# A change to a kernel

A Trainium2 kernel in raw Bass. Each change is traced through the code before it is run; then its result is given, and at the end why.

## The inputs

From the reference program:

~~~python
D_MODEL = 1024
BATCH = 1
SEQ = 512
DEPTH = 1
MIX_WIDTH = D_MODEL
HEAD_DIM = 64
N_HEADS = (MIX_WIDTH // 2) // HEAD_DIM
N_KV_HEADS = 2
ATTN_WIDTH = N_HEADS * HEAD_DIM
KV_WIDTH = N_KV_HEADS * HEAD_DIM
CONV_CH = MIX_WIDTH - ATTN_WIDTH
CONV_GROUPS = CONV_CH // HEAD_DIM
CONV_W = 31
IN_WIDTH = ATTN_WIDTH + 2 * KV_WIDTH + 2 * CONV_CH
Q_BLOCK = 128
GRID_W = 64
ROPE_THETA = 10000.0
ROPE_AXIS_DIM = HEAD_DIM // 2
N_KEYS = 128
N_EXPERTS = N_KEYS * N_KEYS
PEER_HEADS = 8
PEER_DQ = 256
PEER_TOPK = 16
TOKEN_CHUNK = 128
EPS = 1e-6
NORM_EPS = 1e-6
RWKV_HEAD = 64
RWKV_HEADS = D_MODEL // RWKV_HEAD
RWKV_DIM = RWKV_HEADS * RWKV_HEAD
DECAY_LORA = 64
ICLR_LORA = 64
GATE_LORA = 160
GN_EPS = 64e-5
RWKV_SPLIT = (RWKV_DIM, RWKV_DIM, RWKV_DIM, DECAY_LORA, ICLR_LORA, GATE_LORA)
RWKV_COLS = sum(RWKV_SPLIT)
NSA_HEAD = 64
NSA_HEADS = D_MODEL // NSA_HEAD
NSA_GROUPS = 4
NSA_HPG = NSA_HEADS // NSA_GROUPS
NSA_KV = NSA_GROUPS * NSA_HEAD
CMP_BLOCK = 32
SLC_BLOCK = 64
def setup_inputs(seed=0):
    out = dict(first_inputs(seed))
    for name, value in second_inputs(seed + 1).items():
        if name != "x":
            out[name + "_2"] = value
    return out
def setup_inputs(seed=0):
    import zlib
    import numpy as np
    out = dict(_drawn_inputs(seed))
    spreads = {}
    factors = {'q_norm_g': 7.224,
     'k_norm_g': 7.859,
     'conv_ln_b': 3.293,
     'rwkv_ln_b_2': 3.805,
     'cmp_pos_k_2': 8.0,
     'ffn_conv_b_2': 3.555}
    for name, (base, spread) in spreads.items():
        noise = np.random.default_rng([zlib.crc32(name.encode()), seed]).standard_normal(out[name].shape)
        drawn = base * np.exp(spread * noise) if base else spread * noise
        out[name] = __import__('jax').numpy.asarray(drawn.astype(out[name].dtype))
    for name, factor in factors.items():
        out[name] = (out[name] * factor).astype(out[name].dtype)
    return out
~~~

## The kernel

This version passes the check below. Parts that the changes do not touch are left out, as marked.

~~~python
import math
from contextlib import ExitStack
import numpy as np
import concourse.bass as bass
from concourse import mybir
F32 = mybir.dt.float32
BF16 = mybir.dt.bfloat16
U32 = mybir.dt.uint32
ALU = mybir.AluOpType
ACT = mybir.ActivationFunctionType
AX = mybir.AxisListType.X
P = 128
D = 1024
S = 512
NT = S // P
KD = D // P
EPS = 1e-6
HD = 64
NH, NKV = 8, 2
ATT = NH * HD
QKV = ATT + 2 * NKV * HD
CONV_CH = 512
KC = CONV_CH // P
TAPS = 31
# ... lines 25 to 28 left out
GROUP = 4
# ... lines 30 to 33 left out
DT = S - P
TCH = 32
RW_COLS = 3360
# ... lines 37 to 43 left out
NEG = -1e30
# ... lines 45 to 49 left out
COLUMN_AT = {}
_at = 0
for _name, _length in COLUMN_VECTORS:
    COLUMN_AT[_name] = _at
    _at += -(-_length // P)
CONV_AT = _at
# ... lines 56 to 68 left out
class Core:
    def __init__(self, nc, dram, ctx):
        self.nc, self.dram, self.ctx = nc, dram, ctx
        self.ps = ctx.enter_context(nc.psum_tensor("banks", [P, 8, 512], F32))
        self.sems = []
        self.kept_sems = []
    def sb(self, name, shape, dt=F32):
        return self.ctx.enter_context(self.nc.sbuf_tensor(name, shape, dt))
# ... lines 77 to 90 left out
    k.cols = k.sb("cols", [P, N_COLUMNS])
# ... lines 92 to 99 left out
    k.ones1 = k.sb("one_a_row", [P, 1])
# ... lines 101 to 128 left out
        rows, cols = self.quarters[q], slice(0, self.run.width)
# ... lines 130 to 132 left out
        rows, cols = self.quarters[q], slice(0, self.run.width)
# ... lines 134 to 141 left out
class TileNorm:
    def __init__(self, k, ctx, name, gain, banks, xn, first=None):
        def sb(part, shape):
            return ctx.enter_context(k.nc.sbuf_tensor(f"{name}_{part}", shape, F32))
        self.k, self.gain, self.banks, self.xn = k, gain, banks, xn
        self.first = first
# ... lines 148 to 167 left out
    def scale(self, dve, t):
# ... lines 169 to 173 left out
        for h in range(2):
            half = slice(h * 512, (h + 1) * 512)
# ... lines 176 to 187 left out
        bank = self.k.ps[:, self.banks(t, h), :].rearrange("p (c t) -> p c t", t=P)
# ... lines 189 to 201 left out
class BankNorm:
    def __init__(self, k, ctx, name, gain, bank, tmp, junk):
        def sb(part, shape):
            return ctx.enter_context(k.nc.sbuf_tensor(f"{name}_{part}", shape, F32))
        self.k, self.gain, self.bank, self.tmp, self.junk = k, gain, bank, tmp, junk
# ... lines 207 to 236 left out
        for h, half in enumerate(halves):
# ... lines 238 to 241 left out
        for h, half in enumerate(halves):
# ... lines 243 to 251 left out
        self.before, self.enter = before, enter
        self.rows = rows or (lambda local: KD)
        self.sums = sums or (lambda local: (0, True, True))
def stream_product(k, name, runs, slots, first=None, lead=None, tail=None, along=None, beside=None, zeroed=None,
                   split=None, landing=None, later=None):
    nc, ps = k.nc, k.ps
    own = first is None or landing is not None
    if first is None:
        first = landing or First(k, name, runs[0], slots[0])
# ... lines 261 to 474 left out
class PostBetween:
# ... lines 476 to 503 left out
    def vector(self, dve, progress, take):
        post, norm = self.post, self.norm
        def own(t):
# ... lines 507 to 560 left out
        self.k, self.norm, self.first = k, norm, first
# ... lines 562 to 605 left out
        norm, first = self.norm, self.first
# ... lines 607 to 638 left out
NQK = NH + NKV
class MixIn:
    def __init__(self, k, ctx, qkv, ag):
        def sb(name, shape):
            return ctx.enter_context(k.nc.sbuf_tensor(name, shape, F32))
        self.k, self.qkv, self.ag = k, qkv, ag
# ... lines 645 to 680 left out
    def rotate_or_gate(self, dve, c, j, bank):
# ... lines 682 to 685 left out
        t, qkv, st, sq, rope, rot = j, self.qkv, self.st, self.sq, self.rope, self.rot
# ... lines 687 to 694 left out
        for half in range(2):
# ... lines 696 to 707 left out
TENSOR_TILES = 2
DIAG_RING = 4
def mix_heads_and_conv(k, mix, ahead):
    nc, ps = k.nc, k.ps
    qkv, rot, hp, glu_done, rotated = mix.qkv, mix.rot, mix.hp, mix.glu_done, mix.rotated
    with ExitStack() as stage:
        def sb(name, shape, dt=F32):
            return stage.enter_context(nc.sbuf_tensor(name, shape, dt))
        qT = sb("q_columns", [P, 4, S])
        kT = sb("k_columns", [P, 2, S])
        negmax = sb("att_negmax", [P, NT, NH])
        rowsum = sb("att_rowsum", [P, NT, NH])
# ... lines 720 to 723 left out
        vh = sb("att_v_hi", [P, NT, NKV * HD], BF16)
# ... lines 725 to 733 left out
        tap_hi = sb("conv_w_hi", [P, TENSOR_TILES * TAPS], BF16)
        tap_lo = sb("conv_w_lo", [P, TENSOR_TILES * TAPS])
        diag = sb("conv_diagonals", [P, DIAG_RING, 2, TENSOR_TILES, P], BF16)
        taps = k.cols[:, CONV_AT:CONV_AT + TENSOR_TILES * TAPS]
        glu_high = k.sem("conv_glu_high")
# ... lines 739 to 742 left out
        qk_turned = k.sem("qk_turned")
        qk_kept = k.sem("qk_kept")
        scored = k.sem("att_scored")
# ... lines 746 to 750 left out
        v_high = k.sem("att_v_high")
# ... lines 752 to 767 left out
        with nc.Block() as block:
# ... lines 769 to 790 left out
            def _(dve):
# ... lines 792 to 805 left out
                def over_sums(t):
                    dve.wait_ge(summed, NH * (t + 1))
                    link(dve.reciprocal(inv[:, t, :], rowsum[:, t, :]))
# ... lines 809 to 811 left out
                def keep_low(u):
# ... lines 813 to 815 left out
                    dve.tensor_tensor(probTl[:, u % 2], ps[:, 2 + u % 2, :].rearrange("p (s t) -> p s t", t=P),
                                      probTh[:, u % 2], ALU.subtract).then_inc(p_low, 1)
                dve.wait_ge(glu_high, 2)
                dve.tensor_tensor(tap_lo[:], taps, tap_hi[:], ALU.subtract).then_inc(glu_low, 1)
                dve.tensor_tensor(glu[1][:], hp[:, 0:TENSOR_TILES], glu[0][:], ALU.subtract).then_inc(glu_low, 1)
                dve.wait_ge(v_high, 1)
                dve.tensor_tensor(vl[:], qkv[:, :, NQK * HD:], vh[:], ALU.subtract).then_inc(v_low, 1)
                for u, (t, h) in enumerate(units):
                    dve.wait_ge(scored, u + 1)
                    dve.tensor_reduce(negmax[:, t, h:h + 1], ps[:, u % 2, :], AX, ALU.max, negate=True).then_inc(maxed, 1)
                    if u < TAPS:
# ... lines 827 to 834 left out
                for c in range(4):
                    dve.wait_ge(att_hi, c + 1)
                    dve.tensor_tensor(k.xl[:, c, :], ps[:, c, :], k.xh[:, c, :], ALU.subtract).then_inc(att_lo, 1)
# ... lines 838 to 845 left out
                for t in range(NT):
                    dve.tensor_scalar(cv[:, t, :], ps[:, 4 + t, :], mv[:, t, 0:1], ln[:, 2, t:t + 1],
                                      ALU.subtract, ALU.mult).then_inc(conv_scaled, 1)
                for c in range(KC):
                    dve.wait_ge(conv_act, 2 * c + 2)
# ... lines 851 to 861 stand in the diff
                    if u >= 2:
                        act.wait_ge(p_turned, u - 1)
                    act.activation(prob[:, u % 2, :], ps[:, u % 2, :], ACT.Exp, bias=negmax[:, t, h:h + 1],
                                   accum_out=rowsum[:, t, h:h + 1]).then_inc(expd, 1)
# ... lines 866 to 870 left out
                def diagonals(i):
                    if i >= TAPS:
                        return
                    if i == 0:
                        act.wait_ge(glu_low, 1)
                    if i >= DIAG_RING:
                        act.wait_ge(diag_used, i - DIAG_RING + 1)
                    for j in range(TENSOR_TILES):
# ... lines 879 to 890 stand in the diff
                        exponent(u + 1)
                    keep(u)
                    diagonals(u + DIAG_RING - 1)
                    if 8 <= u < 8 + QS:
                        ahead.high(act, u - 8)
                    if u == TAPS:
                        act.wait_ge(diag_used, TAPS)
                        for j in range(TENSOR_TILES):
                            act.activation(cv[:, j, :], ps[:, 4 + j, :], ACT.Identity, bias=k.col("conv_b", j)).then_inc(tiles_kept, 1)
# ... lines 900 to 904 left out
                for c in range(KC):
                    act.wait_ge(conv_back, c + 1)
                    act.activation(silu[:, c, :], ps[:, c, :], ACT.Silu, bias=k.col("conv_ln_b", c),
                                   scale=k.col("conv_ln_g", c)).then_inc(conv_act, 1)
# ... lines 909 to 911 left out
            def _(pe):
                for t in range(NT):
                    pe.wait_ge(rotated, t + 1)
                    for c in range(6):
                        last = pe.transpose(ps[:, c, t * P:(t + 1) * P], rot[:, t, c * P:(c + 1) * P], k.ident[:])
# ... lines 917 to 923 stand in the diff
                    pe.matmul(ps[:, u % 2, :], qT[lo:lo + HD, h // 2, t * P:(t + 1) * P],
                              kT[lo:lo + HD, h // 4, :], start=True, stop=True).then_inc(scored, 1)
                def turn(u):
# ... lines 927 to 932 left out
                def weigh(u):
# ... lines 934 to 940 left out
                    for s in range(NT):
                        for n, (p, v) in enumerate(((probTh, vh), (probTh, vl), (probTl, vh))):
                            last = pe.matmul(ps[:, 6 + t % 2, h * HD:(h + 1) * HD], p[:, u % 2, s, :],
                                             v[:, s, v0:v0 + HD], start=(s == 0 and n == 0), stop=(s == NT - 1 and n == 2))
# ... lines 945 to 950 stand in the diff
                        for n, (w, x) in enumerate(((0, 0), (0, 1), (1, 0))):
# ... lines 952 to 963 stand in the diff
                weigh(NU - 1)
                pe.wait_ge(normed, NT)
                for c in range(4):
# ... lines 967 to 970 left out
                pe.wait_ge(conv_done, (KC - 1 - TENSOR_TILES) * TAPS)
                pe.wait_ge(conv_last_done, TAPS)
# ... lines 973 to 985 left out
class EarlyColumns:
    def __init__(self, k, ctx, rows):
        def sb(name, shape, dt=F32):
            return ctx.enter_context(k.nc.sbuf_tensor(name, shape, dt))
# ... lines 990 to 1015 left out
    def low(self, eng, i):
# ... lines 1017 to 1020 left out
        eng.tensor_tensor(self.ul[:, n], self.u_raw[:, i % 4], self.uh[:, n], ALU.subtract).then_inc(self.u_lo, 1)
# ... lines 1022 to 1053 left out
def pick_experts(k, pq, sel, rows, early):
    nc, ps = k.nc, k.ps
    NHH = 2 * PH
    with ExitStack() as stage:
        def sb(name, shape, dt=F32):
            return stage.enter_context(nc.sbuf_tensor(name, shape, dt))
# ... lines 1060 to 1091 left out
        with nc.Block() as block:
# ... lines 1093 to 1129 left out
            def _(act):
# ... lines 1131 to 1141 left out
                for t in range(NT):
                    for n in range(PER_TILE):
# ... lines 1144 to 1147 left out
                        if n == PER_TILE - 3:
                            act.wait_ge(shifted, t + 1)
                            act.activation(ex[:, t % 2], top[:], ACT.Exp).then_inc(expd, 1)
# ... lines 1151 to 1248 left out
class ExpertRows:
    def __init__(self, k, ctx):
        def sb(name, shape, dt=F32):
            return ctx.enter_context(k.nc.sbuf_tensor(name, shape, dt))
# ... lines 1253 to 1257 left out
        self.first = sb("first_tile_normed", [P, D])
        self.index = sb("first_tile_rows", [P, 2, PH * TOPK], U32)
# ... lines 1260 to 1273 left out
def spread_gates(k, sel, rows, early):
    nc, ps = k.nc, k.ps
# ... lines 1276 to 1284 left out
    with ExitStack() as stage:
# ... lines 1286 to 1288 left out
        first = stage.enter_context(nc.sbuf_tensor("one_hot_first", [P, 2, NB // TI, NKEYS, TI], BF16))
        second = stage.enter_context(nc.sbuf_tensor("one_hot_second", [P, 2, NB // TI, NKEYS, TI], BF16))
# ... lines 1291 to 1388 left out
def sum_pieces(d):
    at0, end, out = d * DT, (d + 1) * DT, []
    while at0 < end:
        stop = min(end, (at0 // 512 + 1) * 512)
        out.append((at0 // 512, at0 % 512, at0 - d * DT, stop - at0))
        at0 = stop
    return out
def run_experts(k, rows):
    nc, ps = k.nc, k.ps
    NG = NKEYS // GROUP
    SCORE_BANK = 6
    with ExitStack() as stage:
        def sb(name, shape, dt=F32):
            return stage.enter_context(nc.sbuf_tensor(name, shape, dt))
# ... lines 1403 to 1406 left out
        vh = sb("v_hi", [P, GROUP, D], BF16)
# ... lines 1408 to 1442 left out
        with nc.Block() as block:
# ... lines 1444 to 1486 left out
            def _(act):
# ... lines 1488 to 1490 left out
                def v_high(g, j):
# ... lines 1492 to 1609 left out
class AfterExperts:
    def __init__(self, k, ctx, norm, first, xn):
        def sb(name, shape):
            return ctx.enter_context(k.nc.sbuf_tensor(name, shape, F32))
        self.k, self.norm, self.first, self.junk = k, norm, first, xn
# ... lines 1615 to 1627 left out
    def add(self, dve, t):
        for h in range(2):
            n = 2 * (t - 1) + h
            half = slice(h * 512, (h + 1) * 512)
# ... lines 1632 to 1645 left out
    def scale(self, dve, t):
# ... lines 1647 to 1685 left out
        norm, first = self.norm, self.first
# ... lines 1687 to 1740 left out
class GateParts:
    RAW = 3
    def __init__(self, k, ctx, count):
        def sb(name, shape, dt=F32):
            return ctx.enter_context(k.nc.sbuf_tensor(name, shape, dt))
# ... lines 1746 to 1754 left out
    def load(self, sp, p):
        if p >= self.RAW:
            sp.wait_ge(self.w_low, p - self.RAW + 1)
        c, half = divmod(p, 2)
        first = RW_COLS + NSA_COLS + half * D + c * P
# ... lines 1760 to 1765 left out
    def low(self, pool, p):
        pool.wait_ge(self.w_high, p + 1)
        pool.tensor_tensor(self.parts[:, p % 2, 1], self.raw[:, p % self.RAW], self.parts[:, p % 2, 0],
                           ALU.subtract).then_inc(self.w_low, 1)
# ... lines 1770 to 1779 left out
def block_one(k):
    nc = k.nc
    with ExitStack() as stage:
        qkv = stage.enter_context(nc.sbuf_tensor("qkv_tokens", [P, NT, QKV], F32))
# ... lines 1784 to 1833 left out
E_HALF = math.exp(-0.5)
RZ = -(-RW_COLS // P)
# ... lines 1836 to 1839 left out
def rwkv_names():
# ... lines 1841 to 1847 left out
    return {
        "first": {
            "scalar": ["kk", "kk2", "swj", "rate", "kp", "root", "-", "factors", "dec1", "dec2", "dec0"],
            "vector": ["-", "clamped", "inverted", "wide", "unit", "-", "sums", "rated", "bt", "at"],
            "tensor": ["decay_in", "rate_in", "norm", "spread"],
            "gpsimd": ["kp", "rk", "ones_rk", "kt"],
        },
        "rest": {
            "scalar": ["gate", "tok0", "tok1", "tok2"],
            "vector": ["bonus", "factors"] + halves,
# ... lines 1858 to 1881 left out
class RwkvSteps:
    def __init__(self, eng, engine, sems):
        self.eng, self.engine, self.sems = eng, engine, sems
# ... lines 1885 to 1887 left out
    def done(self, part, ins, name="-", hold=False):
# ... lines 1889 to 1892 left out
        if hold:
            self.eng.wait_ge(self.sems[part, self.engine], len(names) * self.tile[part] + self.n[part])
    def wait(self, part, engine, j, name):
        if j >= 0:
            names = RW_NAMES[part][engine]
            self.eng.wait_ge(self.sems[part, engine], len(names) * j + names.index(name) + 1)
# ... lines 1899 to 1904 stand in the diff
    return [p for p in range(2 * KD) if before < NM * (p + 1) <= before + DENSE_AT[slot]]
def branches_finished(slot):
    before = sum(LAST_PASSES[:slot])
    return [2 * KD + q for q in range(KD) if before < NM * (q + 1) <= before + LAST_PASSES[slot]]
class RwkvTables:
    def __init__(self, k, ctx):
        def sb(name, shape, dt=F32):
            return ctx.enter_context(k.nc.sbuf_tensor(name, shape, dt))
# ... lines 1913 to 1922 left out
def rwkv_heads(k, low_z, oh, ol, tables, shared, nsa_out, ahead, gates_kept):
    nc, ps = k.nc, k.ps
    NCH = S // P
    M = 2 * NCH
    HALF = P // 2
    BETWEEN, CHAIN, SMALL, GATES = 0, 6, 7, 5
    with ExitStack() as stage:
        def sb(name, shape, dt=F32):
            return stage.enter_context(nc.sbuf_tensor(name, shape, dt))
        ones_h, tri, pair = tables.ones_h, tables.tri, tables.pair
        ones = sb("scan_ones", [P, P])
# ... lines 1934 to 1938 left out
        swj, ratej, kk, kp, kk2, cs, cr, rk = [shared[:, n, :] for n in range(8)]
        dec0, dec1, dec2 = cr, swj, cs
        x_room = k.x[:].rearrange("p t d -> p (t d)")
        bt = sb("b_dec", [P, S])
# ... lines 1943 to 1968 left out
        early_raw = sb("branch_w_raw", [P, KD, P])
        raws = [early_raw[:], in_masked[:, 0], in_masked[:, 1]]
        def by_chunk(t):
# ... lines 1972 to 1977 stand in the diff
            return 2 * slot
        def bank_x(h, slot):
            return 1 + 2 * h + (1 - slot)
# ... lines 1981 to 2016 left out
        with nc.Block() as block:
# ... lines 2018 to 2086 left out
            def _(pool):
# ... lines 2088 to 2102 left out
                def keys(j):
                    steps.begin("first", j)
                    pool.wait_ge(z_landed[j % 2], 48 * (j // 2 + 1))
                    steps.wait("first", "scalar", j, "kp")
                    steps.done("first", pool.tensor_tensor(kp, kp, z2[:, j % 2, 1, :], ALU.mult), "kp", hold=True)
                    steps.wait("rest", "tensor", j - 1, "bonus")
                    steps.done("first", pool.tensor_tensor(rk, z2[:, j % 2, 0, :], kp, ALU.mult), "rk")
                    if j == 0:
                        pool.wait_ge(loaded, 64)
                    steps.done("first", pool.tensor_scalar(ones_rk[:], ones_h[:], vec("rwkv_r_k_2", j), None, ALU.mult), "ones_rk")
                def decayed_keys(j):
                    steps.wait("first", "scalar", j, "dec2")
                    steps.wait("rest", "tensor", j - 1, "gram2")
                    steps.done("first", pool.tensor_tensor(kt[:], kp, dec2, ALU.mult), "kt")
                def decayed_receptance(i):
                    steps.begin("rest", i)
                    steps.wait("first", "scalar", i, "dec0")
# ... lines 2120 to 2124 left out
                def branch_low(q):
                    pool.wait_ge(w_high, q + 1)
                    pool.tensor_tensor(parts[:, (2 * KD + q) % 3, 1], raws[q % 3], parts[:, (2 * KD + q) % 3, 0],
                                       ALU.subtract).then_inc(w_low, 1)
# ... lines 2129 to 2153 left out
            def _(dve):
# ... lines 2155 to 2161 left out
                def first(*a, **kw):
                    steps.done("first", *a, **kw)
# ... lines 2164 to 2168 left out
                    steps.done("finish", *a, **kw)
                def scan(j):
                    steps.begin("first", j)
# ... lines 2172 to 2178 stand in the diff
                    first(dve.tensor_scalar(nrm[:, 1, :], nrm[:, 0, :], 1e-12, None, ALU.max), "clamped", hold=True)
                    first(dve.reciprocal(nrm[:, 1, :], nrm[:, 1, :]), "inverted", hold=True)
                    first(dve.tensor_copy(wide[:].rearrange("p c h e -> p (c h) e"),
                                          nrm[:, 1, :].unsqueeze(2).to_broadcast([P, M, HD])), "wide")
                def unit_keys_and_sums(j):
                    steps.wait("first", "tensor", j, "spread")
                    first(dve.tensor_tensor(kk, kk, ps[:, SMALL, :], ALU.mult), "unit", hold=True)
                    steps.wait("rest", "gpsimd", j - 1, "rt")
# ... lines 2187 to 2200 stand in the diff
                    first(dve.tensor_tensor(at2[:, j % 2, :], kk, dec1, ALU.mult), "at")
                def bonus(j):
                    steps.begin("rest", j)
                    steps.wait("rest", "tensor", j, "bonus")
                    dve.wait_ge(z_landed[j % 2], 48 * (j // 2 + 1))
                    rest(dve.tensor_tensor(bon3[:, j % 3, :], ps[:, SMALL, :], z2[:, j % 2, 2, :], ALU.mult), "bonus")
                def factors(j):
                    steps.wait("first", "scalar", j, "factors")
                    fac = fac3[:, j % 3]
                    rest(dve.tensor_tensor(fac[:, 2, 0:NCH], fac[:, 0, 0:NCH], fac[:, 1, 1:NCH + 1], ALU.mult), "factors")
                def gram(j, g):
# ... lines 2212 to 2215 left out
                    for h, bank in ((1, BETWEEN), (0, SMALL)):
                        rest(dve.copy_predicated(G2[j % 2][:, g, h * NCH:(h + 1) * NCH], mask, by_chunk(ps[:, bank, :])),
                             f"gram{g}{'ab'[h]}")
                def low_of_gram(i):
                    steps.begin("invert", i)
                    for h in range(2):
                        steps.wait("invert", "scalar", i, f"lt{h}")
                        invert(dve.tensor_tensor(LT[:, h, 1], by_chunk(ps[:, bank_xt(h, i % 2), :]), LT[:, h, 0], ALU.subtract),
                               f"lt{h}", hold=h == 1)
# ... lines 2225 to 2241 left out
                def first_low(i):
                    for h in range(2):
                        steps.wait("invert", "scalar", i, f"x0{h}")
                        invert(dve.tensor_tensor(W3[:, h, 1, 1], by_chunk(ps[:, bank_x(h, i % 2), :]), W3[:, h, 0, 1], ALU.subtract),
# ... lines 2246 to 2259 left out
                def chain(j, part):
# ... lines 2261 to 2266 left out
                    if what == 2 and c + 1 < NCH:
                        steps.wait("chain", "tensor", j, f"y{c}")
                        fac = fac3[:, j % 3, 2]
                        if c >= 1:
                            steps.wait("chain", "scalar", j, f"decayed{c}")
                        for h in range(2):
                            own = slice(h * HD, (h + 1) * HD)
                            new, sums = st[own, (c + 1) % 2, own], ps[own, CHAIN, 2 * P + h * HD:2 * P + (h + 1) * HD]
# ... lines 2275 to 2296 left out
                def affine(j):
                    steps.wait("finish", "tensor", j, "y_turned")
                    steps.wait("finish", "scalar", j - 1, "out_hi")
                    end(dve.tensor_scalar(o[:], ps[:, SMALL, :], vec("rwkv_ln_w_2", j), vec("rwkv_ln_b_2", j), ALU.mult, ALU.add),
                        hold=True)
# ... lines 2302 to 2383 left out
                def normed_chunk(c):
# ... lines 2385 to 2392 left out
                    end_last(dve.tensor_tensor(yc8[:, two], y8[:, two], gn[:, 1, two].unsqueeze(2).to_broadcast([P, 2, HD]), ALU.subtract),
                             f"centred{c}")
                    steps.wait("last", "scalar", 0, f"squares{c}")
                    end_last(dve.tensor_reduce(gn[:, 2, two], ysq[:].rearrange("p c (h e) -> p (c h) e", e=HD)[:, two], AX, ALU.add),
                             hold=True)
                    end_last(dve.tensor_scalar(gn[:, 3, two], gn[:, 2, two], 1.0 / HD, GN_EPS, ALU.mult, ALU.add), f"variance{c}")
                    steps.wait("last", "scalar", 0, f"gn_root{c}")
                    end_last(dve.reciprocal(gn[:, 5, two], gn[:, 4, two]), hold=True)
                    end_last(dve.tensor_tensor(yc8[:, two], yc8[:, two], gn[:, 5, two].unsqueeze(2).to_broadcast([P, 2, HD]), ALU.mult),
                             f"normed{c}")
                def out_chunk(c):
# ... lines 2404 to 2407 left out
                    end_last(dve.tensor_scalar(o[:, cols], ps[:, SMALL, cols], vec("rwkv_ln_w_2", j), vec("rwkv_ln_b_2", j), ALU.mult, ALU.add),
                             hold=True)
                    end_last(dve.tensor_tensor(o[:, cols], o[:, cols], bon3[:, j % 3, cols], ALU.add), hold=True)
# ... lines 2411 to 2414 left out
                    end_last(dve.tensor_tensor(ol[:, j, cols], o[:, cols], oh[:, j, cols], ALU.subtract), f"out_lo{c}", hold=c == NCH - 1)
# ... lines 2416 to 2425 left out
            def _(act):
                steps = RwkvSteps(act, "scalar", sems)
                act.wait_ge(low_landed, 16 * (RZ - 3 * KD))
                act.activation(low_z[0:64, 0, :], low_z[0:64, 0, :], ACT.Tanh)
                act.activation(low_z[:, 1, :], low_z[:, 1, :], ACT.Sigmoid)
                act.activation(low_z[0:32, 2, :], low_z[0:32, 2, :], ACT.Sigmoid).then_inc(squashed, 1)
                def first(*a):
                    steps.done("first", *a)
# ... lines 2434 to 2437 left out
                def keys(j):
                    steps.begin("first", j)
                    act.wait_ge(z_landed[j % 2], 48 * (j // 2 + 1))
                    steps.wait("first", "vector", j - 1, "at")
                    first(act.activation(kk, z2[:, j % 2, 1, :], ACT.Copy, scale=vec("rwkv_k_k_2", j)), "kk")
# ... lines 2443 to 2456 stand in the diff
                    first(act.activation(nrm[:, 0, :], ps[:, SMALL, 0:M], ACT.Sqrt), "root")
                def factors(j):
# ... lines 2459 to 2471 stand in the diff
                    steps.wait("finish", "vector", j - 3, "out")
                    rest(act.copy(gate3[:, j % 3, :], ps[:, SMALL, :]), "gate")
                def tokens(j, m):
                    steps.wait("rest", "tensor", j, f"turned{m}")
                    steps.wait("chain", "tensor", j - 2, f"y{NCH - 1}")
                    rest(act.copy(tok2[:, j % 2, m], by_chunk(ps[:, SMALL, :])), f"tok{m}")
                def high_of_gram(i):
                    steps.begin("invert", i)
                    for h in range(2):
                        steps.wait("invert", "tensor", i, f"lt{h}")
                        invert(act.copy(LT[:, h, 0], by_chunk(ps[:, bank_xt(h, i % 2), :])), f"lt{h}")
                def first_high(i):
                    for h in range(2):
                        steps.wait("invert", "tensor", i, f"x0{h}")
                        invert(act.copy(W3[:, h, 0, 1], by_chunk(ps[:, bank_x(h, i % 2), :])), f"x0{h}")
# ... lines 2487 to 2499 left out
                def chain(j, part):
# ... lines 2501 to 2509 left out
                    if what == 2:
                        if c + 1 < NCH:
                            steps.wait("chain", "vector", j, f"state{c + 1}")
                        if 1 <= c + 1 < NCH - 1:
                            steps.done("chain", act.activation(std[:], st[:, (c + 1) % 2, :], ACT.Copy,
                                                               scale=fac3[:, j % 3, 2, c + 1:c + 2]), f"decayed{c + 1}")
# ... lines 2516 to 2639 left out
                def first(*a):
                    steps.done("first", *a)
# ... lines 2642 to 2917 left out
class RwkvIn:
# ... lines 2919 to 2930 left out
    def more_room(self, ctx):
        def sb(name, shape):
            return ctx.enter_context(self.k.nc.sbuf_tensor(name, shape, F32))
# ... lines 2934 to 2943 left out
        cols = self.width(p)
# ... lines 2945 to 2953 left out
        cols = slice(0, self.width(p))
        act.copy(self.wh[:, p % 2, :, cols], self.raw[p % 3][:, :, cols]).then_inc(self.w_high, 1)
    def low(self, pool, p):
        pool.wait_ge(self.w_high, p + 1)
        cols = slice(0, self.width(p))
        pool.tensor_tensor(self.wl[:, p % 2, :, cols], self.raw[p % 3][:, :, cols], self.wh[:, p % 2, :, cols],
                           ALU.subtract).then_inc(self.w_low, 1)
# ... lines 2961 to 2974 left out
    def move(self, act, p):
# ... lines 2976 to 2982 left out
        act.activation(self.shifted_z[rows, p % 2, 1:], self.k.ps[rows, self.bank(p), :], ACT.Copy,
                       scale=self.k.cols[rows, mu + p:mu + p + 1]).then_inc(self.moved, 1)
# ... lines 2985 to 2992 left out
class CompressWeights:
# ... lines 2994 to 2999 left out
    def load(self, k, sp):
# ... lines 3001 to 3003 left out
        for n, name in enumerate(("cmp_w2_k", "cmp_w2_v")):
            for half in range(2):
                sp.dma_start(self.w2[:, n, half, :], k.dram[name]).then_inc(self.loaded, 16)
def nsa_projection(k, ctx, q, ckv, ks, kw, v, gl, cw, ri, ob):
# ... lines 3008 to 3027 left out
    def take_keys(dve, c, j, bank):
# ... lines 3029 to 3037 left out
        for g in range(2):
            own = slice(g * HD, (g + 1) * HD)
# ... lines 3040 to 3057 left out
    first = First(k, "nsa_in", runs[0], k.slot0)
# ... lines 3059 to 3075 left out
class Alibi:
    def __init__(self, k, ctx):
        self.dist = ctx.enter_context(k.nc.sbuf_tensor("distance", [P, S], F32))
        self.bias = ctx.enter_context(k.nc.sbuf_tensor("alibi", [P, 2, S], F32))
# ... lines 3080 to 3084 left out
def nsa_compress(k, ckv, kc, vblk, cw, ri, tables):
    nc, ps = k.nc, k.ps
# ... lines 3087 to 3089 left out
    ka = COLUMN_AT["rwkv_k_a_2"]
    with ExitStack() as stage:
        def sb(name, shape):
            return stage.enter_context(nc.sbuf_tensor(name, shape, F32))
        bias = sb("cmp_bias", [P, 2])
# ... lines 3095 to 3097 left out
        cleared, emptied, summed, biased, hidden, spread, second, lessened = [
            k.sem(f"cmp_{s}") for s in ("cleared", "emptied", "summed", "biased", "hidden", "spread", "second", "lessened")]
        with nc.Block() as block:
# ... lines 3101 to 3140 left out
                    m = pe.matmul(ps[:, 7, g * HD:(g + 1) * HD], hid4[:, g].rearrange("p a n -> p (a n)"), w2[:, 1, 0, :],
                                  start=True, stop=True)
                m.then_inc(second, 1)
                ri.dense(pe, 3 * KD)
# ... lines 3145 to 3152 stand in the diff
                ri.mix(dve, 0)
                dve.wait_ge(summed, 2)
                dve.tensor_copy(bias[:, 1:2], ps[:, 5, 0:1]).then_inc(biased, 1)
                dve.wait_ge(hidden, 2)
# ... lines 3157 to 3161 left out
                halves = [(slice(half * HD, (half + 1) * HD), half) for half in range(2)]
                both = ps[:, 6, 0:P].rearrange("p (g n) -> p g n", g=NSA_G)
                for own, half in halves:
                    dve.tensor_copy(kc[0][own, :, half, :], both[own]).then_inc(kept_high, 1)
                dve.wait_ge(kept_high, 2)
                for own, half in halves:
                    dve.tensor_tensor(kc[1][own, :, half, :], both[own], kc[0][own, :, half, :], ALU.subtract)
# ... lines 3169 to 3176 left out
            def _(act):
                def gelu(n):
                    act.wait_ge(biased, n + 1)
                    act.activation(hid[:, n, :, 0:N_CMP], ps[:, n, 0:NSA_G * N_CMP].rearrange("p (g n) -> p g n", g=NSA_G),
                                   ACT.Gelu_apprx_tanh, bias=bias[:, n:n + 1]).then_inc(hidden, 1)
# ... lines 3182 to 3191 left out
def nsa_compressed_attention(k, q, kc, vblk, gl, gates, ob, ri, tables, alibi):
    nc, ps = k.nc, k.ps
    H = NSA_HEADS
    with ExitStack() as stage:
        def sb(name, shape):
            return stage.enter_context(nc.sbuf_tensor(name, shape, F32))
# ... lines 3198 to 3206 left out
        with nc.Block() as block:
# ... lines 3208 to 3251 left out
            def _(dve):
# ... lines 3253 to 3259 left out
                for t in range(NT):
# ... lines 3261 to 3266 left out
                    dve.tensor_tensor(sc[:, s], sc[:, s], st[:, 0, :].unsqueeze(2).to_broadcast([P, H, 32]),
                                      ALU.subtract).then_inc(shifted, 1)
# ... lines 3269 to 3285 left out
            def _(act):
                act.activation(gates[:], gl[:], ACT.Sigmoid).then_inc(gated, 1)
                for t in range(NT):
# ... lines 3289 to 3291 left out
                    act.activation(ex[:, t % 2], sc[:, t % 2], ACT.Exp).then_inc(expd, 1)
# ... lines 3293 to 3300 left out
def nsa_causal_and_rwkv_in(k, q, ks, kw, v, gates, ob, ri, ali):
    nc, ps = k.nc, k.ps
    H = NSA_HEADS
    units = [(h, t, b) for h in range(H) for t in range(NT) for b in range(2)]
    NU, HU = len(units), 2 * NT
# ... lines 3306 to 3311 left out
    with ExitStack() as stage:
        def sb(name, shape, dt=F32):
            return stage.enter_context(nc.sbuf_tensor(name, shape, dt))
        bias = ali.bias
# ... lines 3316 to 3323 left out
        both = sb("nsa_both", [P, NT, HD])
# ... lines 3325 to 3329 left out
        with nc.Block() as block:
# ... lines 3331 to 3348 left out
            def _(pe):
                def score(u):
# ... lines 3351 to 3353 left out
                    kk = ks if b == 0 else kw
# ... lines 3355 to 3366 left out
                def weigh(u):
# ... lines 3368 to 3372 left out
                    at0 = HD * (u % HU)
# ... lines 3374 to 3391 left out
            def _(act):
                def exponent(u):
# ... lines 3394 to 3399 left out
                    act.activation(prob[:, u % 2, 0:keys(t)], sc[:, u % 3, 0:keys(t)], ACT.Exp, bias=mx[:, u % 3, 0:1],
                                   scale=-1.0, accum_out=tot[:, h % 2, u % HU:u % HU + 1]).then_inc(expd, 1)
# ... lines 3402 to 3423 left out
            def _(dve):
# ... lines 3425 to 3452 left out
                def keep_low(u):
# ... lines 3454 to 3457 left out
                    dve.tensor_tensor(pTl[:, u % 3, 0:t + 1, :], ps[:, 2 + u % 2, 0:keys(t)].rearrange("p (s t) -> p s t", t=P),
                                      pTh[:, u % 3, 0:t + 1, :], ALU.subtract).then_inc(kept_low, 1)
# ... lines 3460 to 3474 left out
def nsa_out_to_parts(k, ob, hi, lo):
    nc, ps = k.nc, k.ps
    turned, high, low, stored = [k.sem(f"nsa_out_{s}") for s in ("turned", "high", "low", "stored")]
    with nc.Block() as block:
# ... lines 3479 to 3497 left out
        def _(dve):
            for d in range(KD):
                dve.wait_ge(high, d + 1)
                dve.tensor_tensor(lo[:, d, :], ps[:, d, :], hi[:, d, :], ALU.subtract).then_inc(low, 1)
class Branches:
# ... lines 3503 to 3507 left out
    def load(self, sp):
        kept = self.k.dram["gate_logits"]
        for n in range(KD // 2):
            own = slice(2 * n, 2 * n + 2)
            sp.dma_start(self.sig[:, own], kept[0:2 * KD].rearrange("(c g) p s -> p c g s", g=2)[:, own]).then_inc(self.landed[n], 16)
            sp.dma_start(self.other[:, own], kept[2 * KD:].rearrange("c p s -> p c s")[:, own]).then_inc(self.landed[n], 16)
# ... lines 3514 to 3519 left out
    def take(self, dve, local, j, bank):
# ... lines 3521 to 3525 left out
        own, theirs = self.sig[:, n, 0, :], self.other[:, n, :]
# ... lines 3527 to 3531 left out
class FeedForward:
# ... lines 3533 to 3549 left out
    def take(self, dve, c, j, bank):
# ... lines 3551 to 3557 left out
        def vec(at0, width):
            return k.cols[:, tile * width + at0:tile * width + at0 + 1]
# ... lines 3560 to 3565 left out
        ins = dve.scalar_tensor_tensor(acc[:, j, :], zin[:, j, 0:S], vec(FCONV_AT, 3), acc[:, j, :], ALU.mult, ALU.add)
# ... lines 3567 to 3576 left out
def branches_to_end(k, ahead, gates_kept):
    with ExitStack() as stage:
        def sb(name, shape, dt=F32):
            return stage.enter_context(k.nc.sbuf_tensor(name, shape, dt))
# ... lines 3581 to 3627 left out
        runs = [branch_run(k, take=branches.take, helper=branches.squash, helper_waits=branches.squash_waits),
# ... lines 3629 to 3631 left out
                Chunks(6, 512, False, down_source, acts=(ph, pl), before=products_ready, rows=down_rows,
                       sums=lambda local: (KD * (local // 2), local < 2, local >= 4))]
        stream_product(k, "late", runs, slots, beside=gates_in, later=rows_in, zeroed=pads, tail=StoreTail(k, last), landing=ahead)
def block_two(k):
    with ExitStack() as mixing:
# ... lines 3637 to 3643 stand in the diff
            ks = [sb(f"nsa_ks_{part}", [P, 2, NSA_G, S], BF16, stage) for part in ("hi", "lo")]
            kw = [sb(f"nsa_kw_{part}", [P, 2, NSA_G, S], BF16, stage) for part in ("hi", "lo")]
            v = [sb(f"nsa_v_{part}", [P, NT, S], BF16, stage) for part in ("hi", "lo")]
            gl = sb("nsa_gate_logits", [P, NT, 48], F32, stage)
# ... lines 3648 to 3665 left out
        with ExitStack() as stage:
            low_z = sb("z_low_rank", [P, RZ - 3 * KD, S], F32, stage)
# ... lines 3668 to 3680 left out
def second_tables():
# ... lines 3682 to 3698 left out
    bias = -slopes[None, :, None] * (t.astype(np.float32)[:, None, None] - mid[None, None, :])
    bias = np.where(ok[:, None, :], bias, np.float32(NEG)).astype(np.float32)
# ... lines 3701 to 3717 left out
    cols = [columns_of(f[n]) for n, _ in COLUMN_VECTORS]
# ... lines 3719 to 3774 left out
~~~

## The check

Each version is built for the chip and then run in the instruction-level simulator with its race detector on. The run must end, and the outputs must be finite and agree with the reference within bounds. A version can fail by a data race, a semaphore race, a deadlock, NaN or inf, wrong values, a read of memory that it has not written, or a refusal by the build. The simulator fills memory that was never written with NaN and refuses most reads of bytes that still belong to an earlier tile.

## Change 1, to the kernel above

~~~diff
--- before.py
+++ after.py
@@ -851,11 +851,6 @@
                     dve.tensor_tensor(k.xl[:, 4 + c, :], silu[:, c, :], k.xh[:, 4 + c, :], ALU.subtract)
             @block.scalar
             def _(act):
-                act.wait_ge(qk_turned, 1)
-                for c in range(4):
-                    act.activation(qT[:, c, :], ps[:, c, :], ACT.Copy, scale=HD ** -0.5).then_inc(qk_kept, 1)
-                for c in range(2):
-                    act.copy(kT[:, c, :], ps[:, 4 + c, :]).then_inc(qk_kept, 1)
                 def exponent(u):
                     t, h = units[u]
                     act.wait_ge(maxed, u + 1)
@@ -879,12 +874,20 @@
                         n = j * TAPS + i
                         act.activation(diag[:, i % DIAG_RING, 0, j, :], k.ident[:], ACT.Copy, scale=taps[:, n:n + 1]).then_inc(diag_made, 1)
                         act.activation(diag[:, i % DIAG_RING, 1, j, :], k.ident[:], ACT.Copy, scale=tap_lo[:, n:n + 1]).then_inc(diag_made, 1)
+                act.copy(tap_hi[:], taps).then_inc(glu_high, 1)
+                act.copy(vh[:], qkv[:, :, NQK * HD:]).then_inc(v_high, 1)
+                act.activation(rowsum[:, 0, 0:1], k.ones1[:], ACT.Exp)
                 act.wait_ge(glu_done, KC)
-                act.copy(tap_hi[:], taps).then_inc(glu_high, 1)
                 act.copy(glu[0][:], hp[:, 0:TENSOR_TILES]).then_inc(glu_high, 1)
-                act.copy(vh[:], qkv[:, :, NQK * HD:]).then_inc(v_high, 1)
+                diagonals(0)
+                act.wait_ge(qk_turned, 1)
+                for c in range(2):
+                    act.copy(kT[:, c, :], ps[:, 4 + c, :]).then_inc(qk_kept, 1)
+                for c in range(4):
+                    act.activation(qT[:, c, :], ps[:, c, :], ACT.Copy, scale=HD ** -0.5).then_inc(qk_kept, 1)
+                diagonals(1)
                 exponent(0)
-                for i in range(DIAG_RING - 1):
+                for i in range(2, DIAG_RING - 1):
                     diagonals(i)
                 for u in range(NU):
                     if u + 1 < NU:
@@ -917,7 +920,7 @@
                 last.then_inc(qk_turned, 1)
                 def score(u):
                     t, h = units[u]
-                    pe.wait_ge(qk_kept, 6)
+                    pe.wait_ge(qk_kept, 3 if u == 0 else max(4, 3 + h // 2) if t == 0 else 6)
                     if u >= 2:
                         pe.wait_ge(expd, u - 1)
                     lo = HD * (h % 2)
@@ -945,6 +948,7 @@
                     last.then_inc(summed, 1)
                 def conv(i):
                     if i == 0:
+                        pe.wait_ge(qk_kept, 2)
                         pe.wait_ge(glu_low, 2)
                     pe.wait_ge(diag_made, 2 * TENSOR_TILES * (i + 1))
                     for j in range(TENSOR_TILES):
@@ -952,12 +956,13 @@
                             last = pe.matmul(ps[:, 4 + j, :], diag[:, i % DIAG_RING, w, j, :], glu[x][:, j, i:i + S],
                                              start=i == 0 and n == 0, stop=i == TAPS - 1 and n == 2)
                     last.then_inc(diag_used, 1)
+                conv(0)
                 score(0)
                 for u in range(NU):
                     if u + 1 < NU:
                         score(u + 1)
-                    if u < TAPS:
-                        conv(u)
+                    if u + 1 < TAPS:
+                        conv(u + 1)
                     turn(u)
                     if u >= 1:
                         weigh(u - 1)
@@ -1899,6 +1904,7 @@
 DENSE_BEGIN = 48
 DENSE_AT = [6] + [3] * 12
 LAST_PASSES = [13] * 12 + [28, 8]
+HALVED = ("rwkv_k_a_2", "rwkv_w0_2", "rwkv_a0_2")
 NM = 3 * KD
 def gates_finished(i, slot):
     before = DENSE_BEGIN + sum(DENSE_AT) * i + sum(DENSE_AT[:slot])
@@ -1972,6 +1978,9 @@
             return t.rearrange("p (c t) -> p c t", t=P)
         def vec(name, j):
             return k.cols[:, COLUMN_AT[name] + j:COLUMN_AT[name] + j + 1]
+        def half(name, j):
+            at0 = RZ + KD + KD * HALVED.index(name) + j
+            return k.one_less[:, at0:at0 + 1]
         def blocks(t, b, odd):
             return t.rearrange("p m (n two b) -> p m n two b", two=2, b=b)[:, :, :, odd, :]
         def xt_at(slot):
@@ -2172,7 +2181,7 @@
                     steps.wait("first", "scalar", j, "swj")
                     steps.wait("first", "gpsimd", j - 1, "kt")
                     for c in range(NCH):
-                        ins = dve.tensor_tensor_scan(by_chunk(cs)[:, c, :], ones[:], swj[:, c * P:(c + 1) * P], 0.0, ALU.mult, ALU.add)
+                        ins = dve.tensor_tensor_scan(by_chunk(cs)[:, c, :], ones[:], swj[:, c * P:(c + 1) * P], 0.0, ALU.add, ALU.add)
                     first(ins)
                 def norms(j):
                     steps.wait("first", "scalar", j, "root")
@@ -2187,14 +2196,14 @@
                     cs3 = by_chunk(cs)
                     first(dve.tensor_tensor(by_chunk(cr), cs3, cs3[:, :, P // 2 - 1:P // 2].to_broadcast([P, NCH, P]), ALU.subtract),
                           hold=True)
-                    first(dve.tensor_tensor(swj, cr, swj, ALU.subtract), "sums")
+                    first(dve.scalar_tensor_tensor(swj, cr, -1.0, swj, ALU.add, ALU.subtract), "sums")
                 def rated_keys(j):
                     steps.wait("first", "scalar", j, "rate")
-                    first(dve.scalar_tensor_tensor(ratej, kk, -1.0, ratej, ALU.mult, ALU.mult), "rated", hold=True)
+                    first(dve.scalar_tensor_tensor(ratej, ratej, 1.0, kk, ALU.add, ALU.mult), "rated", hold=True)
                 def decayed_b(j):
                     steps.wait("first", "scalar", j, "dec2")
                     steps.wait("rest", "tensor", j - 1, "gram1")
-                    first(dve.tensor_tensor(bt[:], ratej, dec2, ALU.mult), "bt")
+                    first(dve.scalar_tensor_tensor(bt[:], ratej, -0.5, dec2, ALU.mult, ALU.mult), "bt")
                 def decayed_a(j):
                     steps.wait("first", "scalar", j, "dec1")
                     steps.wait("chain", "tensor", j - 2, f"rhs{NCH - 1}")
@@ -2443,14 +2452,14 @@
                     first(act.activation(kk2, z2[:, j % 2, 1, :], ACT.Square, scale=vec("rwkv_k_k_2", j)), "kk2")
                 def decay_in(j):
                     steps.wait("first", "tensor", j, "decay_in")
-                    first(act.activation(swj, ps[:, SMALL, :], ACT.Sigmoid, bias=vec("rwkv_w0_2", j)), "swj")
+                    first(act.activation(swj, ps[:, SMALL, :], ACT.Tanh, bias=half("rwkv_w0_2", j), scale=0.5), "swj")
                 def rate(j):
                     steps.wait("first", "tensor", j, "rate_in")
-                    first(act.activation(ratej, ps[:, SMALL, :], ACT.Sigmoid, bias=vec("rwkv_a0_2", j)), "rate")
+                    first(act.activation(ratej, ps[:, SMALL, :], ACT.Tanh, bias=half("rwkv_a0_2", j), scale=0.5), "rate")
                 def key_factor(j):
                     steps.wait("first", "scalar", j, "rate")
                     steps.wait("first", "gpsimd", j - 1, "kt")
-                    first(act.activation(kp, ratej, ACT.Identity, bias=k.one_less[:, RZ + j:RZ + j + 1], scale=vec("rwkv_k_a_2", j)),
+                    first(act.activation(kp, ratej, ACT.Identity, bias=k.one_less[:, RZ + j:RZ + j + 1], scale=half("rwkv_k_a_2", j)),
                           "kp")
                 def root(j):
                     steps.wait("first", "tensor", j, "norm")
@@ -2459,13 +2468,13 @@
                     steps.wait("first", "vector", j, "sums")
                     steps.wait("chain", "vector", j - 3, f"state{NCH - 1}")
                     fac = fac3[:, j % 3]
-                    first(act.activation(fac[:, 0, 0:NCH], by_chunk(cr)[:, :, P - 1], ACT.Exp, scale=-E_HALF))
-                    first(act.activation(fac[:, 1, 0:NCH], by_chunk(cs)[:, :, P // 2 - 1], ACT.Exp, scale=-E_HALF), "factors")
+                    first(act.activation(fac[:, 0, 0:NCH], by_chunk(cr)[:, :, P - 1], ACT.Exp, scale=-0.5 * E_HALF))
+                    first(act.activation(fac[:, 1, 0:NCH], by_chunk(cs)[:, :, P // 2 - 1], ACT.Exp, scale=-0.5 * E_HALF), "factors")
                 def decays(j):
                     steps.wait("first", "scalar", j, "factors")
-                    first(act.activation(dec1, swj, ACT.Exp, scale=-E_HALF), "dec1")
-                    first(act.activation(dec2, cr, ACT.Exp, scale=E_HALF), "dec2")
-                    first(act.activation(dec0, cr, ACT.Exp, scale=-E_HALF), "dec0")
+                    first(act.activation(dec1, swj, ACT.Exp, scale=-0.5 * E_HALF), "dec1")
+                    first(act.activation(dec2, cr, ACT.Exp, scale=0.5 * E_HALF), "dec2")
+                    first(act.activation(dec0, cr, ACT.Exp, scale=-0.5 * E_HALF), "dec0")
                 def gate(j):
                     steps.begin("rest", j)
                     steps.wait("rest", "tensor", j, "gate")
@@ -3145,8 +3154,11 @@
             @block.vector
             def _(dve):
                 dve.tensor_scalar(k.one_less[:, 0:RZ], k.cols[:, mu:mu + RZ], -1.0, 1.0, ALU.mult, ALU.add)
-                dve.tensor_scalar(k.one_less[:, RZ:RZ + KD], k.cols[:, ka:ka + KD], -1.0, 1.0, ALU.mult,
-                                  ALU.add).then_inc(lessened, 1)
+                dve.tensor_scalar(k.one_less[:, RZ:RZ + KD], k.cols[:, ka:ka + KD], -0.5, 1.0, ALU.mult, ALU.add)
+                for n, name in enumerate(HALVED):
+                    at0, own = RZ + KD + KD * n, COLUMN_AT[name]
+                    ins = dve.tensor_scalar(k.one_less[:, at0:at0 + KD], k.cols[:, own:own + KD], 0.5, None, ALU.mult)
+                ins.then_inc(lessened, 1)
                 dve.wait_ge(summed, 1)
                 dve.tensor_copy(bias[:, 0:1], ps[:, 4, 0:1]).then_inc(biased, 1)
                 dve.wait_ge(lessened, 1)
@@ -3637,7 +3649,7 @@
         def sb(name, shape, dt=F32, stage=mixing):
             return stage.enter_context(k.nc.sbuf_tensor(name, shape, dt))
         oah, oal, room = k.oah, k.oal, k.room
-        k.one_less = sb("one_less", [P, RZ + KD])
+        k.one_less = sb("one_less", [P, RZ + 4 * KD])
         with ExitStack() as stage:
             ob = sb("nsa_out", [P, NT, D], F32, stage)
             q = [sb(f"nsa_q_{part}", [P, KD, S], BF16, stage) for part in ("hi", "lo")]
~~~

### Trace

1. Hunks in order.
- ACT preamble of `mix_heads_and_conv`: the six PSUM copies guarded by `qk_turned` leave their first place.
- ACT after `diagonals`: `tap_hi`, `vh` and a new Exp into `rowsum[:, 0, 0:1]` come first, then `glu[0]`, `diagonals(0)`, two `kT` copies, four `qT` copies, `diagonals(1)`, `exponent(0)`, `diagonals(2)`.
- PE `score`: the `qk_kept` threshold is now 3, 4 to 6, or 6.
- PE `conv(0)`: gains a wait `qk_kept` 2. `conv(0)` goes before `score(0)`, and the loop runs `conv(u + 1)`.
- Constant `HALVED` and helper `half` index `k.one_less`.
- DVE scan, `sums`, `rated`, `bt`: new ops and constants.
- ACT: Sigmoid becomes Tanh, `kp` takes new operands, five Exp scales are halved.
- `nsa_compress`: one_less gets 0.5 factors and three more groups. Its width becomes `RZ + 4 * KD`.

2. Transposes and evacuation. PE writes banks 0..5 and increments `qk_turned` on the last transpose. ACT waits for 1, then copies bank 4 and bank 5 (`qk_kept` 1, 2) and banks 0..3 (3, 4, 5, 6). ScalarE is strict FIFO, so value n means the first n copies are complete. Does `conv(0)` overwrite K transposes in banks 4 and 5 too early? It writes `ps[:, 4 + j, :]` for j = 0, 1, after `pe.wait_ge(qk_kept, 2)`. Both banks are read by then, and ACT is on banks 0..3 while PE writes 4 and 5, so no bank is shared.

3. Score thresholds. u = 0 writes bank 0 and reads `qT[:, 0]` and `kT[:, 0]`; value 3 covers both kT copies and bank 0. u = 1, if it is t = 0, h = 1, waits max(4, 3) = 4: bank 1 is emptied and q chunk 0 kept. h = 2 waits 4 and reads chunk 1, kept at 4. h = 4 waits 5 for chunk 2, h = 6 waits 6 for chunk 3. Should the left-out `units` list go head first, u = 1 has t = 1 and waits 6, which is also enough. Every listed read is covered.

4. Could `turn(0)` write bank 2 before ACT has read it at `qk_kept` 5? The lines of `turn` are left out, but it transposes `prob`, which only `exponent` writes with `.then_inc(expd, 1)`. `exponent(0)` stands on ACT after all six copies, so any wait that makes prob readable also covers banks 2 and 3. `weigh` uses banks 6 and 7, which the q and k transposes do not touch.

5. Deadlock walk at the start. ACT issues tap_hi (glu_high 1), vh (v_high 1), Exp, waits `glu_done`, then glu[0] (glu_high 2). DVE waits glu_high 2 and gives glu_low 1 for tap_lo, then 2. ACT's `diagonals(0)` waits glu_low 1 and makes diag_made 4. ACT then needs qk_turned, which PE gives without needing ACT. PE `conv(0)` wants qk_kept 2, glu_low 2, diag_made 4: all come. Next are `score(0)`, `score(1)`, then `conv(1)`, which wants diag_made 8. That comes from `diagonals(1)`, issued before `exponent(0)`, so PE reaches `turn(0)`, on which ACT's `keep(0)` depends.

6. Middle and last trips. At loop trip u PE runs `conv(u + 1)`. The diagonal for u + 1 is issued on ACT in trip u - 2, or before the loop for 1 and 2. At u = 10, conv(11) needs the diagonal from trip 8; ACT's trip 10 issues diagonal 13 after waiting diag_used 10, met by conv(9) in PE trip 8. At u = 29 PE runs conv(30), the last, with `stop`. ACT at u = 31 waits diag_used 31, met in PE trip 29. Total convs are 1 + 30 = 31. The ring has four slots, and diagonal i waits diag_used i - 3, so slot reuse is unchanged.

7. The moved reads. `tap_hi` reads `k.cols` and `vh` reads V columns of `qkv`, now before any wait in this block. Who writes them? V comes from the projection through PSUM; that belongs to the product stage before this one. The lines with the drain of V and the load of `cols` are left out. Nothing printed shows a write to V or to the columns inside this block. This remains the least certain spot, with no fault visible. `glu[0]` keeps its `glu_done` wait, since `hp` is what that semaphore guards.

8. The Exp on `k.ones1` writes `rowsum[:, 0, 0:1]`, [P,1] to [P,1], legal on ScalarE. `exponent(0)` later writes the same cell by `accum_out`. Is that WAW ordered? The Exp precedes the glu[0] increment on a FIFO engine, DVE waits glu_high 2, and ACT waits glu_low 1 in `diagonals(0)`. The chain returns to ACT before `exponent(0)`. The final value is the real sum, and `over_sums` waits for `summed`. `one_a_row` belongs to the setup; its fill is in left-out lines.

9. Decay algebra. sigmoid(x + w) = 0.5(1 + T), T = tanh(0.5x + 0.5w). ACT's `scale=0.5` with bias 0.5w gives T. The scan with add, add accumulates 1 + state + T, which is twice the old sum. cr is a difference, so twice the old. `(cr + -1.0) - swj` is cr - (1 + T), twice the old cr - sigmoid. All five Exp scales are ±0.5·E_HALF, signs kept: fac 0, fac 1, dec1 and dec0 negative, dec2 positive. Consistent, and the loss near T = -1 is absolute rounding only.

10. Rate algebra. The old kp was 1 - ka + ka·sigmoid, which equals (1 - 0.5ka) + 0.5ka·T. The bias is the group rewritten with -0.5, and the scale is `half("rwkv_k_a_2", j)`. Old rated was -kk·sigmoid; now ratej = (T + 1)·kk and bt takes -0.5. Does `rated` overwrite T before ACT's kp reads it? `norms` waits `root`, which follows `kp` in the scalar list, and `unit` comes after that. Another reader of ratej would be in left-out lines; none is printed.

11. Table indices. RZ = 27, KD = 8. The old groups end at 35; the three new ones start at 35, 43, 51 and end at 59 = RZ + 4·KD. `half` uses the same formula, with j at most 7. Growth is 96 bytes per partition; the total cannot be formed. The writers are DVE ops in order, with `lessened` on the last, and ACT's reads sit in a later block within `mixing`. The form `0.5, None, ALU.mult` has the same shape as the printed `ones_rk` call. Is `half` shadowed? The loop variable `half` printed in the compress block is in another function.

12. New operands: `scalar_tensor_tensor` with immediates over full 128-partition SBUF tensors starts in one quadrant, so the quadrant hang rule does not apply. Tanh reads PSUM with a [P,1] bias, which ScalarE allows.

13. Weighing: no failure follows from the printed lines. The riskiest new access is `conv(0)` into banks 4 and 5 beside ACT's q copies, closed by `pe.wait_ge(qk_kept, 2)`; after it come the early reads of V and the taps, which rest on unseen lines. The forecast is a pass.

Verdict before the run: it passes the check (chance of passing: 86 in 100).

### Result

The version passed the check.

## Why change 1 passed

A near version failed with a data race:

~~~text
PsumBankConflict: PSUM bank conflict (core 0): PE WRITE(banks) and the earlier Activation READ(banks) both use PSUM bank 1, partitions 0-31, and nothing orders them: the earlier instruction is Activation instruction #53 and engine PE is only synchronized with Activation instructions through #52.
Prior Instruction I-1229 : ACT Activation out=[dt.float32@q_columns_set+512:[[2048, 128], [1, 512]]] in=[dt.float32@banks_set+512:[[4096, 128], [1, 512]], 0, 0.125, 0] func=ActivationFunctionType.Copy  update:S[qk_kept]++1
[cut]
~~~

From that version to this one:

~~~diff
--- before.py
+++ after.py
@@ -921,5 +921,5 @@
                 def score(u):
                     t, h = units[u]
-                    pe.wait_ge(qk_kept, 3 + h // 2 if t == 0 else 6)
+                    pe.wait_ge(qk_kept, 3 if u == 0 else max(4, 3 + h // 2) if t == 0 else 6)
                     if u >= 2:
                         pe.wait_ge(expd, u - 1)
~~~

It could most easily have broken where PE begins scoring while ACT is still emptying the transposes. ACT counts `qk_kept` 1 and 2 for the two `kT` copies (banks 4, 5), then 3, 4, 5, 6 for the `qT` copies of banks 0, 1, 2, 3. `score(u)` writes `ps[:, u % 2, :]`, so `score(1)` overwrites bank 1, which is free only at value 4.

The passing line is `pe.wait_ge(qk_kept, 3 if u == 0 else max(4, 3 + h // 2) if t == 0 else 6)`. In the near version `3 + h // 2 if t == 0 else 6` gives 3 for t = 0, h = 1, because `h // 2` tracks only the q chunk read, not the bank written.

The message fits: the earlier access is I-1229, the ACT copy that reads `banks_set+512` (bank 1) into `q_columns_set+512` with scale 0.125, instruction #53. PE is synchronized through #52, the bank 0 copy. The PE write is likely `score(1)`; the message does not name its instruction. The passing `max(4, ...)` closes exactly that pair.

The deciding order comes from the code and the message. The Trainium skill's PSUM page adds that two engines on one bank and quadrant collide on trn2; the near version on a chip is not run.

The trace in hindsight. The forecast was right. Step 3 decided it: "waits max(4, 3) = 4: bank 1 is emptied" is the protection whose absence the near version's run shows. Step 13 put the greatest risk at `conv(0)` in banks 4 and 5; the near version broke in bank 1 instead, though the trace had closed that place too.

Recounted and sound: diag_made 4 and 8, diag_used 10 and 31, 31 convs, thresholds 3 to 6, index end 59, 96 bytes of growth, and the doubled decay and rate factors.

Steps 3, 4, 7, 8 and 10 leaned partly on left-out lines: `units`, `turn`, the V drain and column load, the fill of `one_a_row`, and other readers of `ratej`. The pass settles these for the checker only.

To carry over. When a single wait for all PSUM evacuations is split into thresholds per use, check for each matmul both the copy that made its operand and the copy that empties the bank it writes, starting with the second trip, where bank and operand index differ.
